# A change to a kernel

A Trainium2 kernel in Tile for eight cores. Each change is traced through the code before it is run; then its result is given, and at the end why.

## The inputs

From the reference program:

~~~python
D_MODEL = 1024
BATCH = 1
SEQ = 256
DEPTH = 2
CTX_LEN = 256
GRID_W = 64
EPS = 1e-6
A_HEADS = 4
A_QK = 128
A_V = 256
A_WIDTH = A_HEADS * A_V
A_CHUNK = 64
F_BIAS_LO = 3.0
F_BIAS_HI = 6.0
B_HEADS = 8
B_QK = 64
B_V = 128
B_WIDTH = B_HEADS * B_V
B_QBLOCK = 128
ROPE_AXIS_DIM = B_QK // 2
ROPE_THETA = 10000.0
C_GROUPS = 4
C_GROUP_DIM = 256
C_WIDTH = C_GROUPS * C_GROUP_DIM
N_BRANCH = 3
COL_SIZES = (
    A_HEADS * A_QK, A_HEADS * A_QK, A_WIDTH, 4 * A_HEADS, A_WIDTH, A_WIDTH,
    B_HEADS * 2 * B_QK, B_HEADS * 2 * B_QK, B_WIDTH, B_WIDTH,
    C_WIDTH, C_WIDTH,
    N_BRANCH * D_MODEL,
)
D_IN = 2 * A_HEADS * A_QK + 3 * A_WIDTH + 4 * A_HEADS + 4 * B_HEADS * B_QK + 2 * B_WIDTH + 2 * C_WIDTH + N_BRANCH * D_MODEL
kernel_name = "hybrid_mlstm_diffattn_fourier_prefix_block"
_drawn_inputs = setup_float32
def setup_float32(seed: int = 0) -> dict:
    key = jax.random.key(0)
    ks = jax.random.split(key, 24)
    f32 = jnp.float32
    nrm = lambda k, shape, s: jax.random.normal(k, shape, f32) * s
    f_base = jnp.linspace(F_BIAS_LO, F_BIAS_HI, A_HEADS, dtype=f32)
    zeros_h = jnp.zeros((A_HEADS,), f32)
    b_if = jnp.concatenate([zeros_h, f_base, zeros_h, f_base])[None, :] + nrm(ks[8], (DEPTH, 4 * A_HEADS), 0.1)
    return {
        "x": nrm(ks[0], (BATCH, SEQ, D_MODEL), 1.0),
        "c": nrm(ks[1], (BATCH, D_MODEL), 1.0),
        "ctx": nrm(ks[2], (BATCH, CTX_LEN, D_MODEL), 1.0),
        "c_ctx": nrm(ks[3], (D_MODEL,), 1.0),
        "norm_w": 1.0 + nrm(ks[4], (DEPTH, D_MODEL), 0.02),
        "w_ada": nrm(ks[5], (DEPTH, D_MODEL, 3 * D_MODEL), 0.5 * D_MODEL ** -0.5),
        "b_ada": nrm(ks[6], (DEPTH, 3 * D_MODEL), 0.02),
        "w_in": nrm(ks[7], (DEPTH, D_MODEL, D_IN), D_MODEL ** -0.5),
        "b_if": b_if,
        "a_norm_w": 1.0 + nrm(ks[9], (DEPTH, A_WIDTH), 0.02),
        "q_norm_w": 1.0 + nrm(ks[10], (DEPTH, B_QK), 0.02),
        "k_norm_w": 1.0 + nrm(ks[11], (DEPTH, B_QK), 0.02),
        "lambda_q1": nrm(ks[12], (DEPTH, B_QK), 0.1),
        "lambda_k1": nrm(ks[13], (DEPTH, B_QK), 0.1),
        "lambda_q2": nrm(ks[14], (DEPTH, B_QK), 0.1),
        "lambda_k2": nrm(ks[15], (DEPTH, B_QK), 0.1),
        "subln_w": 1.0 + nrm(ks[16], (DEPTH, B_V), 0.02),
        "w_a_out": nrm(ks[17], (DEPTH, A_WIDTH, D_MODEL), A_WIDTH ** -0.5),
        "w_b_out": nrm(ks[18], (DEPTH, B_WIDTH, D_MODEL), B_WIDTH ** -0.5),
        "w_c_out": nrm(ks[19], (DEPTH, C_WIDTH, D_MODEL), C_WIDTH ** -0.5),
        "w_out": nrm(ks[20], (DEPTH, D_MODEL, D_MODEL), D_MODEL ** -0.5),
    }
def setup_float32(seed=0):
    import zlib
    import numpy as np
    out = dict(_drawn_inputs(seed))
    spreads = {}
    factors = {'norm_w': 8.0,
     'b_ada': 2.995,
     'a_norm_w': 8.0,
     'q_norm_w': 8.0,
     'k_norm_w': 8.0,
     'lambda_q1': 8.0,
     'lambda_k1': 6.671,
     'lambda_q2': 6.597,
     'lambda_k2': 8.0,
     'subln_w': 8.0}
    for name, (base, spread) in spreads.items():
        noise = np.random.default_rng([zlib.crc32(name.encode()), seed]).standard_normal(out[name].shape)
        drawn = base * np.exp(spread * noise) if base else spread * noise
        out[name] = jnp.asarray(drawn.astype(out[name].dtype))
    for name, factor in factors.items():
        out[name] = (out[name] * factor).astype(out[name].dtype)
    return out
def setup_inputs():
    return {k: jnp.asarray(v).astype(jnp.bfloat16) for k, v in setup_float32(0).items()}
~~~

## The kernel

This version passes the check below. Parts that the changes do not touch are left out, as marked.

~~~python
import math
import einops
import ml_dtypes
import numpy as np
import concourse.bass as bass
from concourse import mybir
F32 = mybir.dt.float32
F16 = mybir.dt.float16
BF = mybir.dt.bfloat16
I32 = mybir.dt.int32
ALU = mybir.AluOpType
ACT = mybir.ActivationFunctionType
AX = mybir.AxisListType
EPS = 1e-6
GROUPS = [list(range(8))]
O_AQ, O_AK, O_AV, O_AG, O_AO, O_AZ = 0, 512, 1024, 2048, 2064, 3088
O_BQ, O_BK, O_BV, O_BZ, O_CU, O_CZ, O_MG = 4112, 5136, 6160, 7184, 8208, 9232, 10256
def input_shard_spec():
    s = ("core_a", "core_b", "hbm")
    return {
        "w_a_out": (None, None, s),
        "w_b_out": (None, None, s),
        "w_c_out": (None, None, s),
        "w_out": (None, None, s),
        "a_norm_w": (None, s),
        "w_ada": (None, None, s),
        "b_ada": (None, s),
    }
def _consts():
# ... lines 30 to 44 left out
    C, S = np.cos(ang) / 16, np.sin(ang) / 16
# ... lines 46 to 55 left out
class _Tile:
    def __init__(self, pool, shape, dt, name, tag, bufs, dyn, psum):
        self.pool, self.shape, self.dt, self.name, self.tag, self.bufs = pool, shape, dt, name, tag, bufs
        self.dyn, self.psum = dyn, psum
        self.real, self.ops, self.acc = None, [], []
        n = int(np.prod(shape[1:]))
        self.sh = np.broadcast_to(np.arange(n).reshape([1] + list(shape[1:])), shape)
    def __getitem__(self, i):
        return _AP(self, [], self.sh, self.dt)[i]
class _AP:
    def __init__(self, root, chain, sh, dt):
        self.root, self.chain, self.sh, self.dt = root, chain, sh, dt
    def _n(self, op, sh, dt=None):
        return _AP(self.root, self.chain + [op], sh, dt or self.dt)
    def __getitem__(self, i):
        t = i if isinstance(i, tuple) else (i,)
        u = tuple(slice(0, x.size) if isinstance(x, bass.DynSlice) else x for x in t)
        return self._n(("__getitem__", (i,), {}), self.sh[u])
    def rearrange(self, pat, **kw):
        return self._n(("rearrange", (pat,), kw), einops.rearrange(self.sh, pat, **kw))
    def unsqueeze(self, a):
        return self._n(("unsqueeze", (a,), {}), np.expand_dims(self.sh, a))
    def to_broadcast(self, shape):
        return self._n(("to_broadcast", (shape,), {}), np.broadcast_to(self.sh, shape))
    def bitcast(self, dt):
        return self._n(("bitcast", (dt,), {}), self.sh, dt)
    def span(self):
        x = self.sh[:1]
        return int(x.min()), int(x.max())
    def free(self):
        return int(np.prod(self.sh.shape[1:]))
    def get(self):
        r = self.root
        if r.real is None:
# ... lines 90 to 94 left out
            r.real = r.pool.tile(r.shape, r.dt, **kw)
# ... lines 96 to 101 left out
class _Pool:
    def __init__(self, rec, pool, bufs=1, dyn=False, psum=False):
        self.rec, self.pool, self.bufs, self.dyn, self.psum = rec, pool, bufs, dyn, psum
    def tile(self, shape, dt, name, tag=None, bufs=None):
        t = _Tile(self.pool, list(shape), dt, name, tag or name, bufs, self.dyn, self.psum)
        self.rec.add_tile(t, bufs or self.bufs)
        return t
# ... lines 109 to 111 left out
    def __init__(self, rec, eng, nc_eng):
        self.rec, self.eng, self.e = rec, eng, nc_eng
    def __getattr__(self, meth):
        def f(*a, **kw):
            return self.rec.add(self.eng, self.e, meth, a, kw)
        return f
def _aps(a, kw):
    outs, ins = [], []
    for i, x in enumerate(a):
        if isinstance(x, _AP):
            (outs if i == 0 else ins).append(x)
    for k, x in kw.items():
        if isinstance(x, _AP):
            (outs if k in ("out", "accum_out") else ins).append(x)
    return outs, ins
class _Rec:
    SERVES = {"exp": ("exp", "both"), "tanh": ("exp",), "ln": ("ln", "both"), "pre": ("both",)}
    LAT = {"PE": 130, "ACT": 190, "DVE": 130, "POOL": 150, "SP": 0}
# ... lines 130 to 142 left out
    def add_tile(self, t, bufs):
        key = (id(t.pool), t.tag)
        t.key = key
        t.prev = None
        if t.dyn:
            self.caps[key] = bufs
            return
        l = self.tags.setdefault(key, [])
        if len(l) >= bufs:
            t.prev = l[-bufs]
        l.append(t)
# ... lines 154 to 210 left out
    def add(self, eng, e, meth, a, kw):
        after = kw.pop("after", ())
# ... lines 213 to 222 left out
        if meth == "dma_start":
# ... lines 224 to 227 left out
            if outs:
# ... lines 229 to 232 left out
                def run():
                    op.hold = e.dma_start(**{k: r(v) for k, v in kw.items()})
                    if prev is not None:
                        self.tc.add_manual_dep(op.hold.ins if hasattr(op.hold, "ins") else op.hold, (prev.hold.ins if hasattr(prev.hold, "ins") else prev.hold).name,
                                               mybir.DependencyInfo(mybir.DependencyClass.Sync, mybir.DependencyReason.DATA), reason="queue depth")
# ... lines 238 to 257 left out
        def run():
            d, s = dst.get(), src.get()
            with tc.collective(replica_groups=GROUPS, shared_outs=[d], sems=1, stream=stream) as c:
                (rv,) = c.sems
                c.remote_dma_broadcast_einops(d, s, remote_sem=rv, repeat=pat)
                c.wait_inc(rv, 16, acquire=[d])
        op.run = run
        self._link(op, [dst], [src])
    def gap(self, o, s):
        return 0 if (s.eng == o.eng and (o.eng == "PE" or (o.eng == "SP" and s is not o.dep))) else o.lat
    def schedule(self):
# ... lines 269 to 271 left out
        for o in ops:
            o.npred = len(o.preds)
            for q in o.preds:
                q.succs.append(o)
        wire = lambda o: (650 if o.kind == "ag" else 0) + o.nbytes / (350.0 if o.kind == "ag" or getattr(o, "wide", False) else 180.0)
        for o in reversed(ops):
            o.prio = max([s.prio + self.gap(o, s) + (0 if s.eng == o.eng == "SP" and s is not o.dep else wire(o)) for s in o.succs] + [wire(o)]) + o.cost
            o.prio = max(o.prio, o.bonus) + o.extra + (1250 if o.kind == "dma" else 0)
        engs = ("PE", "ACT", "DVE", "POOL", "SP")
        free = dict.fromkeys(engs, 0.0)
# ... lines 282 to 303 left out
        while len(done) < len(ops):
            while unsched[up] in done:
                up += 1
            top = unsched[up].prio
            best = None
            for e in engs:
# ... lines 310 to 313 left out
                for o in cs:
                    r = max(o.ready, free[e])
                    ok = True
                    for t in o.tiles:
                        if t.dyn and t not in open_:
                            s = slots[t.key]
                            if not s:
                                ok = False
                                break
                            r = max(r, min(s))
                            if t.psum and sum(x <= r for x in s) <= 2 and o.prio < top - 4000:
                                ok = False
                                break
                    if ok:
                        lst.append((r, o))
                if not lst:
                    continue
                t0 = min(r for r, _ in lst)
                r, o = max(((r, o) for r, o in lst if r <= t0 + 40), key=lambda z: z[1].prio - (1300 if (z[1].tab and tab not in self.SERVES[z[1].tab]) else 0))
                if best is None or r < best[0]:
                    best = (r, o)
# ... lines 335 to 339 left out
            for t in o.tiles:
                if t.dyn and t not in open_:
                    s = slots[t.key]
                    ok = [x for x in s if x <= r]
                    ok = max(ok) if ok else min(s)
                    if t.psum and e == "PE" and t.dt == F32 and t.shape[0] == 128 and int(np.prod(t.shape[1:])) >= 128:
                        ok, warm = min(s), t
                        since = max(ok, free[e])
                    s.remove(ok)
                    open_.add(t)
            c = o.cost
            if e == "PE":
                t = since if warm is not None else r
                w = min(256, int(np.prod(warm.shape[1:]))) if warm is not None else 0
                while t > 24000 and t + 250 < r:
                    n = int((t + 8600) / 3413.33)
                    while tick < n:
                        streak = streak + 1 if count >= 3060 else 0
                        count = 0.0
# ... lines 359 to 362 left out
                n = int((r + 8600) / 3413.33)
                while tick < n:
                    streak = streak + 1 if count >= 3060 else 0
                    count = 0.0
# ... lines 367 to 369 left out
                count += o.cols[0]
            if o.tab and tab not in self.SERVES[o.tab]:
                c += 1300
                tab = self.SERVES[o.tab][0]
            free[e] = r + c
            if e == "PE": self.pe.append((o, r, c))
            if o.nbytes:
                st = max(free[e] + (1250 if o.kind == "dma" else 0), dma_free)
                dma_free = st + wire(o)
                o.fin = dma_free
# ... lines 380 to 386 left out
            for t in o.tiles:
                left[t] -= 1
                tend[t] = max(tend.get(t, 0), o.fin + o.lat)
                if left[t] == 0 and t.dyn:
                    slots[t.key].append(tend[t])
            for s in o.succs:
                s.ready = max(s.ready, free[e] if (s.eng == e == "SP" and s is not o.dep) else o.fin + self.gap(o, s))
                s.npred -= 1
                if s.npred == 0:
                    cand[s.eng].append(s)
        self.span = max(o.fin for o in ops)
        import collections as _c
        mm = _c.OrderedDict()
        for r, o in [z for z in out if not isinstance(z[1], tuple)]:
# ... lines 401 to 404 left out
            else:
                mm[k][2] = max(mm[k][2], o.fin); mm[k][3] += o.cost
        for n, a, b, c in mm.values(): print("MODEL", n, a, b, c)
        print("MODELSPAN", self.span)
        for o, r, c in self.pe: print("MPE", r, c, self.outs_of[o].name)
        return [o for _, o in out]
    def pad(self, tile, n):
        o = tile[:]
        if len(tile.shape) == 3:
            o = o.rearrange("p a b -> p (a b)")
        lhsT, rhs = self.padding
        self.nc.tensor.matmul(o[:, 0:n].get(), lhsT=lhsT.get(), rhs=rhs[:, 0:n].get(), start=True, stop=True)
    def emit(self):
        order = self.schedule()
        E = mybir.EngineType
        with self.tc.manual_schedule(engines={E.PE, E.Activation, E.DVE, E.Pool, E.SP}):
            for o in order:
                if isinstance(o, tuple):
                    self.pad(*o)
                else:
                    o.run()
def kernel(tc, ins, outs):
    with tc.sbuf_pool(name="cst", bufs=1) as cp, tc.sbuf_pool(name="wts", bufs=1) as wp, \
            tc.sbuf_pool(name="wk", bufs=1) as kp, tc.sbuf_pool(name="rot", bufs=2) as rp, \
            tc.psum_pool(name="ps", bufs=8) as pp:
        K = _Kernel(tc, ins, outs, cp, wp, kp, rp, pp)
        K.run()
        K.rec.padding = (K.id16b[:], K.neg[:])
        with tc.nc.allow_non_contiguous_dma(reason="small columns"):
            K.rec.emit()
class _Kernel:
    def __init__(self, tc, ins, outs, cp, wp, kp, rp, pp):
        self.tc, self.nc, self.ins, self.outs = tc, tc.nc, ins, outs
        nc = self.nc
        self.rec = R = _Rec(tc)
        self.cp, self.wp, self.kp = _Pool(R, cp), _Pool(R, wp), _Pool(R, kp)
        self.rp, self.pp = _Pool(R, rp, 2, True), _Pool(R, pp, 8, True, True)
        self.V, self.A, self.G = _Eng(R, "DVE", nc.vector), _Eng(R, "ACT", nc.scalar), _Eng(R, "POOL", nc.gpsimd)
        self.T, self.SY = _Eng(R, "PE", nc.tensor), _Eng(R, "SP", nc.sync)
        self.pid = nc.partition_id()
        self.head = self.pid // 2
        self.par = self.pid % 2
    def ps(self, shape, dt=F32):
        return self.pp.tile(shape, dt, name="ps", tag="ps")
    def stt(self, out, in0, sc, in1, op0, op1, **kw):
        return self.V.scalar_tensor_tensor(out, in0, sc, in1, op0, op1, **kw)
    def f1k(self):
        return self.rp.tile([128, 256], F32, name="f1k", tag="f1k", bufs=6)
    def rsqrt(self, dst, v, n, nm):
        V, stt = self.V, self.stt
        if n <= 2:
            self.G.tensor_tensor(dst, v, self.mh[:, 0:n], ALU.pow)
            return
        t = self.rp.tile([128, 16], I32, name="nwt_i")
        y = self.rp.tile([128, 16], F32, name="nwt_y")
        a = self.rp.tile([128, 16], F32, name="nwt_a")
        V.tensor_scalar(t[:, :n], v.bitcast(I32), 1, None, ALU.logical_shift_right)
        V.tensor_scalar(y[:, :n].bitcast(I32), t[:, :n], -1.0, 1597463007.0, ALU.mult, ALU.add)
        for it in range(2):
            o = dst if it == 1 else y[:, :n]
            stt(a[:, :n], y[:, :n], -0.5, y[:, :n], ALU.mult, ALU.mult)
            V.tensor_tensor(a[:, :n], a[:, :n], v, ALU.mult)
            stt(o, a[:, :n], 1.5, y[:, :n], ALU.add, ALU.mult)
    def allgather(self, dst, src, stream, pat="R p f -> S p R f", extra=0):
        self.rec.extra = extra
        self.rec.add_ag(dst, src, stream, pat)
        self.rec.extra = 0
    def load_late(self, l, part):
        src = self.ins["w_in"][l].rearrange("(k p) c -> p k c", p=128)
        for nm, off in (("cz", O_CZ), ("bz", O_BZ), ("az", O_AZ), ("ao", O_AO), ("mg2", O_MG + 2048), ("mg1", O_MG + 1024), ("mg0", O_MG))[4 * part:4 + 3 * part]:
            t = self.wp.tile([128, 8, 128], BF, name=f"w_{nm}{l}")
            self.SY.dma_start(out=t[:], in_=src[:, :, bass.ds(self.pid * 128 + off, 128)])
            self.W[l][nm] = t
    def load_w(self, l, mid=None):
        nc, SY, wp, ins, pid, head = self.nc, self.SY, self.wp, self.ins, self.pid, self.head
        src = ins["w_in"][l].rearrange("(k p) c -> p k c", p=128)
        W = {}
        def one(nm, offs):
            t = wp.tile([128, 8, 128 * len(offs)], BF, name=f"w_{nm}{l}", tag=f"w_{nm}{l}")
            for i, off in enumerate(offs):
                SY.dma_start(out=t[:, :, i * 128:(i + 1) * 128], in_=src[:, :, bass.ds(off, 128)])
            W[nm] = t
        qk = wp.tile([128, 8, 260], BF, name=f"w_qk{l}")
        g = wp.tile([128, 8, 16], BF, name=f"w_g16{l}")
# ... lines 489 to 503 left out
        t = wp.tile([128, 8, 256], BF, name=f"w_cu{l}")
# ... lines 505 to 507 left out
    def load_consts(self):
        nc, SY, cp, kp, ins, pid, par, dr = self.nc, self.SY, self.cp, self.kp, self.ins, self.pid, self.par, self.dr
        anw = cp.tile([128, 2], BF, name="anw")
        sub = cp.tile([128, 2], BF, name="sub")
        f32 = cp.tile([128, 642], F32, name="c_f32")
        SY.dma_start(out=f32[:], in_=dr["f32"][:, :])
        self.tri = f32[:, 0:384]
        self.rope = f32[:, 384:640].rearrange("p (a i x) -> p a i x", a=2, i=2)
        prm = {}
        for key, n in (("q_norm_w", 64), ("k_norm_w", 64), ("lambda_q1", 64), ("lambda_k1", 64), ("lambda_q2", 64), ("lambda_k2", 64), ("b_if", 16)):
            t = cp.tile([128, 2, n], BF, name="b_" + key)
            SY.dma_start(out=t[:], in_=ins[key].rearrange("(o l) c -> o l c", o=1).to_broadcast([128, 2, n]))
            prm[key] = t
        self.rm = f32[0:8, 640:642]
        sel = cp.tile([72, 1024], F16, name="c_sel")
        SY.dma_start(out=sel[:], in_=dr["sel"][:, :])
        self.sel = sel
        self.r3 = cp.tile([72, 128], BF, name="r3")
        self.G.memset(self.r3[:], 0.0)
        self.neg = cp.tile([128, 256], BF, name="neg16")
        SY.dma_start(out=self.neg[:], in_=dr["neg"][:, :])
        f16 = cp.tile([128, 1152], F16, name="c_f16")
# ... lines 530 to 532 left out
        self.ch = cp.tile([128, 4, 128], F16, name="c_ch")
# ... lines 534 to 538 left out
        self.xo = kp.tile([128, 4, 128], BF, name="xo", tag="D12")
        SY.dma_start(out=self.xo[:, 0:2, :], in_=ins["ctx"][0].rearrange("(t p) d -> p t d", p=128)[:, :, bass.ds(pid * 128, 128)])
        SY.dma_start(out=self.xo[:, 2:4, :], in_=ins["x"][0].rearrange("(t p) d -> p t d", p=128)[:, :, bass.ds(pid * 128, 128)])
    def gate_on(self, nm, ap):
        t = self.cp.tile([128, 2], ap.dt, name="on_" + nm)
        self.SY.dma_start(out=t[:], in_=ap)
    def load_wo(self, l):
        t = self.wp.tile([128, 4, 8, 128], BF, name=f"wo{l}")
        for i, nm in enumerate(("w_c_out", "w_b_out", "w_a_out", "w_out")):
            self.SY.dma_start(out=t[:, i, :, :], in_=self.ins[nm][l].rearrange("(k p) c -> p k c", p=128))
        self.WO[l] = t
    def load_ada(self, l):
        w = self.wp.tile([128, 8, 384], BF, name=f"wada{l}", tag="wada")
        src = self.ins["w_ada"][l].rearrange("(p k) c -> p k c", k=8)
        for h in range(2):
            self.SY.dma_start(out=w[:, 4 * h:4 * h + 4, :], in_=src[:, 4 * h:4 * h + 4, :])
        self.wada[l] = w
    def loads(self):
        nc, SY, cp, kp, ins, pid, par = self.nc, self.SY, self.cp, self.kp, self.ins, self.pid, self.par
# ... lines 558 to 561 left out
        self.mh = cp.tile([128, 2], F32, name="mh")
        self.G.memset(self.mh[:], -0.5)
        self.cc2 = cp.tile([128, 2, 8], BF, name="cc2")
        SY.dma_start(out=self.cc2[:, 0, :], in_=ins["c"][0].rearrange("(p k) -> p k", k=8))
        SY.dma_start(out=self.cc2[:, 1, :], in_=ins["c_ctx"][:].rearrange("(p k) -> p k", k=8))
        self.bada = cp.tile([128, 2, 3], BF, name="bada")
        nw16 = cp.tile([16, 128], BF, name="nw16")
        SY.dma_start(out=nw16[:], in_=ins["norm_w"].rearrange("l (k p) -> (l k) p", p=128))
        self.nw16 = nw16
        id32 = cp.tile([128, 128], F32, name="id32")
        SY.dma_start(out=id32[:], in_=dr["id32"][:, :])
        self.id32 = id32
        self.xt = []
        for nm, i in (("ctx", 0), ("x", 1)):
            t = kp.tile([128, 2, 1024], BF, name=f"xt{i}", tag=f"yaA{i}")
# ... lines 577 to 587 left out
    def cond_pre(self):
        V, A, cp = self.V, self.A, self.cp
        cf = cp.tile([128, 2, 8], F32, name="cf")
        V.tensor_copy(cf[:], self.cc2[:])
        th = cp.tile([128, 2, 8], F32, name="cth")
        A.activation(th[:], cf[:], ACT.Tanh, scale=0.5)
        self.tanh_end = th[:]
        self.stt(th[:], th[:], 1.0, cf[:], ALU.add, ALU.mult)
        V.tensor_scalar(th[:], th[:], 0.5, None, ALU.mult)
        sc4 = cp.tile([128, 8, 4], F16, name="sc4")
        V.tensor_copy(sc4[:, :, 0:2], th[:].rearrange("p j k -> p k j"))
        V.tensor_tensor(sc4[:, :, 2:4], th[:].rearrange("p j k -> p k j"), sc4[:, :, 0:2], ALU.subtract)
        self.sc4 = sc4
        self.badaf = cp.tile([128, 2, 3], F32, name="badaf")
        V.tensor_copy(self.badaf[:], self.bada[:])
        self.nwf = cp.tile([128, 2, 8], F32, name="nwf")
        nwc = cp.tile([16, 128], F32, name="nwc")
        V.tensor_copy(nwc[:], self.nw16[:])
        pn = self.ps([128, 16])
        self.T.transpose(pn[:], nwc[:], self.id32[0:16, 0:16])
        V.tensor_copy(self.nwf[:].rearrange("p l k -> p (l k)"), pn[:])
        self.AB, self.GT, self.own = [None] * 2, [None] * 2, [None] * 2
    def cond(self, l):
        V, cp, T = self.V, self.cp, self.T
# ... lines 612 to 615 left out
        mt = cp.tile([128, 3, 2], F32, name="mt")
        own = cp.tile([128, 3, 2], F32, name=f"own{l}")
# ... lines 618 to 620 left out
        g = cp.tile([128, 8, 3, 2], F32, name=f"ada{l}")
# ... lines 622 to 625 left out
        ab = cp.tile([128, 8, 4], F32, name=f"ab{l}")
# ... lines 627 to 630 left out
        gt = cp.tile([128, 2], F32, name=f"gt{l}")
        V.tensor_scalar(gt[:], flat[:, bass.ds(self.pid * 2 + 32, 2)], 0.5, None, ALU.mult)
        self.GT[l] = gt
    def small_params(self, l):
        V, A, G, cp, rp, P_, stt = self.V, self.A, self.G, self.cp, self.rp, self.prm, self.stt
        li = 0.8 - 0.6 * math.exp(-0.3 * l)
        pr = cp.tile([128, 2, 64], F32, name="lampr")
        G.tensor_tensor(pr[:, 0, :], P_["lambda_q1"][:, l, :], P_["lambda_k1"][:, l, :], ALU.mult)
        G.tensor_tensor(pr[:, 1, :], P_["lambda_q2"][:, l, :], P_["lambda_k2"][:, l, :], ALU.mult)
        sm = cp.tile([128, 2], F32, name="lamsm")
        V.tensor_reduce(sm[:], pr[:], AX.X, ALU.add)
        ex = cp.tile([128, 2], F32, name="lamex")
        A.activation(ex[:], sm[:], ACT.Exp)
        lm = cp.tile([128, 4], F32, name=f"lam{l}")
        lam = cp.tile([128, 2], F32, name="lamv")
# ... lines 646 to 651 left out
        P = {"lm": lm}
        wq = cp.tile([128, 2, 2, 64], F32, name="wqk")
# ... lines 654 to 657 left out
        ws = cp.tile([128, 4, 64], F32, name="wqs")
# ... lines 659 to 661 left out
        cw = cp.tile([128, 2, 4, 64], F32, name="cw")
        sw = cp.tile([128, 2, 4, 64], F32, name="sw")
# ... lines 664 to 667 left out
        aw = cp.tile([128, 2], F32, name=f"aw{l}")
# ... lines 669 to 671 left out
        bif = cp.tile([128, 4], F32, name=f"bif{l}")
# ... lines 673 to 675 left out
    def h0_stats(self):
        V, A, kp, rp = self.V, self.A, self.kp, self.rp
        self.dhl = []
        for H in range(2):
            ssq = kp.tile([128, 2], F32, name=f"ssq{H}")
            scr2 = kp.tile([128, 2, 1024], BF, name=f"scr{H}", tag=f"ycA{H}")
# ... lines 682 to 688 left out
            rstd = kp.tile([128, 2], F32, name=f"rstd{H}")
            self.rsqrt(rstd[:], ssq[:], 2, "x")
            d = kp.tile([128, 2, 2, 128], BF, name=f"dhl{H}", tag=f"D1{H}")
            for j in range(2):
                d32 = rp.tile([128, 128], F32, name="d32")
# ... lines 694 to 697 left out
    def h0(self):
        V, A, G, T, kp = self.V, self.A, self.G, self.T, self.kp
        self.hhi = [[None] * 8, [None] * 8]
        self.hlo = [[None] * 8, [None] * 8]
        AB = self.AB[0]
        for H in range(2):
            q = 1 - H
            lo8 = kp.tile([128, 8, 256], F16, name=f"hlo{H}", tag=f"ybA{H}")
            for k in range(8):
# ... lines 707 to 710 left out
                hi = kp.tile([128, 256], F16, name=f"hhi{H}{k}")
# ... lines 712 to 717 left out
    def residual0(self):
        id16b = self.cp.tile([128, 128], BF, name="id16b")
        self.id16b = id16b
        self.V.tensor_copy(id16b[:], self.id32[:])
    def xres0(self):
        self.xres = []
        for H in range(2):
            p = self.ps([128, 256], BF)
            for j in range(2):
                self.T.transpose(p[:, j * 128:(j + 1) * 128], self.xo[:, H * 2 + j, :], self.id16b[:])
            t = self.kp.tile([128, 256], F32, name=f"xres{H}")
            self.A.copy(t[:], p[:])
            self.xres.append(t)
    def h1(self, H):
        V, A, T, kp, rp = self.V, self.A, self.T, self.kp, self.rp
        xall, ssqa = self.xall[H], self.ssqa[H]
        sq1 = kp.tile([128, 2], F32, name=f"ssq{H}")
        V.tensor_reduce(sq1[:], ssqa[:].rearrange("p r f -> p f r"), AX.X, ALU.add)
        V.tensor_scalar(sq1[:], sq1[:], 1.0 / 1024, EPS, ALU.mult, ALU.add)
        rstd = kp.tile([128, 2], F32, name=f"rstd{H}")
        self.rsqrt(rstd[:], sq1[:], 2, "x")
        rb = self.ps([128, 256])
        for j in range(2):
            d32 = rp.tile([128, 128], F32, name="d32")
# ... lines 742 to 744 left out
        rbs = kp.tile([128, 256], F32, name=f"rbs{H}", tag=f"y2{H}")
        A.copy(rbs[:], rb[:])
        for k in range(8):
            u = self.f1k()
            (self.G if k in (3, 5, 7) else V).tensor_tensor(u[:], xall[:, k, :], rbs[:], ALU.mult)
            hi = kp.tile([128, 256], F16, name=f"hhi{H}{k}")
# ... lines 751 to 754 left out
            self.hhi[H][k] = hi
    def proj_tok(self, p, i, w, lo=False):
        H, c = i // 2, slice((i % 2) * 128, (i % 2) * 128 + 128)
        for k in range(8):
            self.T.matmul(p, lhsT=self.hhi[H][k][:, c], rhs=w(k), start=k == 0, stop=(k == 7 and not lo))
        if lo:
            for k in range(8):
                self.T.matmul(p, lhsT=self.hlo[H][k][:, c], rhs=w(k), start=False, stop=k == 7)
    def proj_T(self, l, name, H, lo=False):
        p = self.ps([128, 256])
        w = self.W[l][name]
        for k in range(8):
            self.T.matmul(p[:], lhsT=w[:, k, :], rhs=self.hhi[H][k][:], start=k == 0, stop=(k == 7 and not lo))
        if lo:
            for k in range(8):
                self.T.matmul(p[:], lhsT=w[:, k, :], rhs=self.hlo[H][k][:], start=False, stop=k == 7)
        return p
    def qk_gates(self, l, H):
        V, A, G, T, kp, rp = self.V, self.A, self.G, self.T, self.kp, self.rp
        W, P = self.W[l], self.P[l]
        first = l == 0
        L = self.L
        if H == 0:
            L["gat"] = kp.tile([128, 2, 8], F32, name="gat")
# ... lines 779 to 784 left out
        sqb = kp.tile([128, 2, 4], F32, name=f"sqb{H}")
# ... lines 786 to 788 left out
        for j in range(2):
# ... lines 790 to 802 left out
            t = kp.tile([128, 256], F32, name=f"qk32{i}")
# ... lines 804 to 810 left out
        rsb = kp.tile([128, 2, 4], F32, name=f"rsb{H}")
        self.rsqrt(rsb[:].rearrange("p j g -> p (j g)"), sb, 8, "b")
        dtq = F32 if first else F16
        idq = self.id32 if first else self.id16
        pT = self.ps([128, 2, 256], dtq)
        for j in range(2):
            r1 = self.f1k()
            o = kp.tile([128, 256], dtq, name=f"qkn{j}")
# ... lines 819 to 827 left out
            V.tensor_tensor(o[:, c].rearrange("p (g x) -> p g x", x=64), r1[:, c].rearrange("p (g x) -> p g x", x=64),
                            rsb[:, j, g0:4].unsqueeze(2).to_broadcast([128, ng, 64]), ALU.mult)
            for a in range(g0 // 2, 2):
                T.transpose(pT[:, a, j * 128:(j + 1) * 128], o[:, a * 128:(a + 1) * 128], idq[:])
        a0 = g0 // 2
        hi = kp.tile([128, 2, 256], F16, name=f"qkh{H}")
        A.copy(hi[:, a0:2, :], pT[:, a0:2, :])
        L["qkh"][H] = hi
        if first:
            lo = kp.tile([128, 2, 256], F16, name=f"qkl{H}")
            V.tensor_tensor(lo[:], pT[:], hi[:], ALU.subtract)
            L["qkl"][H] = lo
    def akq(self, l, H):
        V, A, kp = self.V, self.A, self.kp
        first, L = l == 0, self.L
        for nm, sc in (("ak", 1.0), ("aq", 128 ** -0.5)):
            if H == 0 and nm == "aq" and not first:
                continue
            p = self.proj_T(l, nm, H, lo=first)
            hi = kp.tile([128, 256], F16, name=f"{nm}h{H}")
            A.activation(hi[:], p[:], ACT.Copy, scale=sc)
            L[f"{nm}h{H}"] = hi
            if first:
                lo = kp.tile([128, 256], F16, name=f"{nm}l{H}")
                self.stt(lo[:], p[:], sc, hi[:], ALU.mult, ALU.subtract)
                L[f"{nm}l{H}"] = lo
    def vals(self, l, H):
        p = self.ps([128, 2, 256])
        for j in range(2):
            self.proj_tok(p[:, j, :], H * 2 + j, lambda k: self.W[l]["v"][:, k, :])
        t = self.kp.tile([128, 2, 2, 129], F16, name=f"vt{H}")
        self.A.copy(t[:, :, :, 0:128], p[:].rearrange("p j (a x) -> p j a x", a=2))
        self.G.memset(t[:, :, 0, 128:129], 1.0)
        self.L[f"vt{H}"] = t
    def gates(self, l):
        V, A, G, T, kp, stt = self.V, self.A, self.G, self.T, self.kp, self.stt
        tri, id32, rm = self.tri, self.id32, self.rm
        L = self.L
        ig, fg = L["gat"][:, 0, :], L["gat"][:, 1, :]
        A.preload_act_table_set("natural_log_exp_and_others", after=[self.tanh_end])
        na = kp.tile([128, 8], F32, name="g_na")
        stt(na[:], fg, -1.0, fg, ALU.mult, ALU.min)
        ex = kp.tile([128, 8], F32, name="g_ex")
        A.activation(ex[:], na[:], ACT.Exp)
        A.activation(ex[:], ex[:], ACT.Ln, bias=1.0)
        lf = kp.tile([128, 2, 4], F32, name="g_lf")
        stt(lf[:].rearrange("p d j -> p (d j)"), fg, 0.0, ex[:], ALU.min, ALU.subtract)
        pre = kp.tile([128, 2, 4], F32, name="g_pre")
        G.memset(pre[:, :, 0:1], 0.0)
        V.tensor_copy(pre[:, :, 1:2], lf[:, :, 0:1])
        V.tensor_tensor(pre[:, :, 2:3], lf[:, :, 0:1], lf[:, :, 1:2], ALU.add)
        V.tensor_tensor(pre[:, :, 3:4], pre[:, :, 2:3], lf[:, :, 2:3], ALU.add)
        pb = self.ps([128, 8])
        for d in range(2):
            T.matmul(pb[:, d * 4:d * 4 + 4], lhsT=tri[:, d * 128:(d + 1) * 128], rhs=lf[:, d, :], start=True, stop=False)
            T.matmul(pb[:, d * 4:d * 4 + 4], lhsT=tri[:, 256:384], rhs=pre[:, d, :], start=False, stop=True)
        bc = kp.tile([128, 2, 8], F32, name="g_bc")
        V.tensor_tensor(bc[:, 0, :], ig, pb[:], ALU.subtract)
        V.tensor_copy(bc[:, 1, :], pb[:])
        pt = self.ps([8, 256])
        T.transpose(pt[:, 0:128], bc[:, 0, :], id32[:])
        T.transpose(pt[:, 128:256], bc[:, 1, :], id32[:])
        cr = kp.tile([8, 256], F32, name="g_cr")
        V.tensor_copy(cr[:], pt[:])
        m1 = kp.tile([8, 128], F32, name="g_m1")
        m2 = kp.tile([8, 128], F32, name="g_m2")
        V.tensor_tensor_scan(m1[:], cr[:, 0:128], cr[:, 0:128], -3.0e38, ALU.max, ALU.max)
        V.tensor_tensor_scan(m2[:, ::-1], cr[:, 0:128][:, ::-1], cr[:, 0:128][:, ::-1], -3.0e38, ALU.max, ALU.max)
        pm = self.ps([8, 16])
        T.transpose(pm[0:1, 0:8], m1[:, 127:128], id32[0:8, 0:8])
        px = kp.tile([1, 2, 4], F32, name="g_px")
        tm = pm[0:1, 0:8].rearrange("p (d j) -> p d j", d=2)
        G.memset(px[:, :, 0:1], -3.0e38)
        V.tensor_copy(px[:, :, 1:2], tm[:, :, 0:1])
        V.tensor_tensor(px[:, :, 2:3], px[:, :, 1:2], tm[:, :, 1:2], ALU.max)
        V.tensor_tensor(px[:, :, 3:4], px[:, :, 2:3], tm[:, :, 2:3], ALU.max)
        pm2 = self.ps([8, 1])
        T.matmul(pm2[:], lhsT=px[:].rearrange("p d j -> p (d j)"), rhs=id32[0:1, 0:1], start=True, stop=True)
        V.tensor_scalar(m1[:], m1[:], rm[:, 0:1], None, ALU.mult)
        stt(m1[:], m2[:], rm[:, 1:2], m1[:], ALU.mult, ALU.add)
        V.tensor_scalar(m1[:], m1[:], pm2[:], -1.0, ALU.max, ALU.mult)
        rr = kp.tile([8, 128], F32, name="g_r")
        V.tensor_tensor(rr[:], m1[:], cr[:, 128:256], ALU.min)
        q1 = kp.tile([8, 128], BF, name="g_q1")
        q2 = kp.tile([8, 128], BF, name="g_q2")
        e1 = kp.tile([8, 128], F32, name="g_e1")
        r3 = self.r3
        V.tensor_copy(q1[:], rr[:])
        V.tensor_tensor(e1[:], rr[:], q1[:], ALU.subtract)
        A.copy(r3[0:8, :], q1[:])
        V.tensor_copy(q2[:], e1[:])
        A.copy(r3[32:40, :], q2[:])
        V.tensor_tensor(r3[64:72, :], e1[:], q2[:], ALU.subtract)
        pr = self.ps([128, 8])
        T.transpose(pr[:], rr[:], id32[0:8, 0:8])
        flo = kp.tile([128, 8], F32, name="g_fl")
        V.tensor_tensor(flo[:], pr[:], bc[:, 1, :], ALU.subtract)
        A.activation(flo[:], flo[:], ACT.Exp)
        L["flo"], L["ct"] = flo, bc[:, 0, :]
    def decay(self, l, H):
        A, T, kp, L = self.A, self.T, self.kp, self.L
# ... lines 929 to 931 left out
        for d in range(2):
            for j in range(2):
                x = d * 4 + H * 2 + (j ^ d)
                s = slice(j * 128, (j + 1) * 128)
                T.matmul(dg[:, d, s], lhsT=sel[:, x * 128:(x + 1) * 128], rhs=self.r3[:], start=True, stop=False)
                T.matmul(dg[:, d, s], lhsT=self.id16b[:], rhs=self.neg[:, d * 128:(d + 1) * 128], start=False, stop=True)
        for d in range(2):
            for j in range(2):
                if H == 0 and j == d:
                    continue
                x = d * 4 + H * 2 + (j ^ d)
                s = slice(j * 128, (j + 1) * 128)
                T.matmul(rb[:, d, s], lhsT=sel[:, x * 128:(x + 1) * 128], rhs=self.r3[:], start=True, stop=True)
        D = {}
        for js in range(2 * H + 2):
            t = kp.tile([128, 2, 256], F16, name=f"D{H}{js}")
# ... lines 948 to 960 left out
    def mlstm(self, l, H):
        V, A, G, T, kp, rp, L, stt = self.V, self.A, self.G, self.T, self.kp, self.rp, self.L, self.stt
        first = l == 0
        D = L[f"D{H}"]
        for js in range(2 * H + 2):
            hs, s = js // 2, slice((js % 2) * 128, (js % 2) * 128 + 128)
            p = self.ps([128, 256])
            T.matmul(p[:], lhsT=L[f"akh{hs}"][:, s], rhs=L[f"aqh{H}"][:], start=True, stop=not first)
            if first:
                T.matmul(p[:], lhsT=L[f"akh{hs}"][:, s], rhs=L[f"aql{H}"][:], start=False, stop=False)
                T.matmul(p[:], lhsT=L[f"akl{hs}"][:, s], rhs=L[f"aqh{H}"][:], start=False, stop=True)
            t = D[js]
            if hs < H:
                V.tensor_tensor(t[:], t[:], p[:].unsqueeze(1).to_broadcast([128, 2, 256]), ALU.mult)
            else:
                j = js % 2
                V.tensor_tensor(t[:, j, :], t[:, j, :], p[:], ALU.mult)
                V.tensor_tensor(t[:, 1 - j, s], t[:, 1 - j, s], p[:, s], ALU.mult)
        ssa = kp.tile([128, 2], F32, name=f"ssa{H}")
        hs_ = []
        for j in range(2):
# ... lines 982 to 988 left out
            rd = rp.tile([128, 2], F32, name="rden")
# ... lines 990 to 992 left out
            h = kp.tile([128, 128], F32, name=f"ha{H}{j}")
            A.activation(h[:], p[:, 0, 0:128], ACT.Copy, scale=rd[:, 0:1])
            stt(h[:], p[:, 1, 0:128], rd[:, 1:2], h[:], ALU.mult, ALU.add)
            scr = rp.tile([128, 128], F32, name="scr3")
            A.activation(scr[:], h[:], ACT.Square, accum_out=ssa[:, j:j + 1])
            hs_.append(h)
        sga = kp.tile([128, 8, 2], F32, name=f"sga{H}")
        self.allgather(sga[:], ssa[:], "ss")
        L[f"ha{H}"], L[f"sga{H}"] = hs_, sga
    def a_out(self, l, H):
        V, A, T, kp, rp, L, stt = self.V, self.A, self.T, self.kp, self.rp, self.L, self.stt
# ... lines 1004 to 1009 left out
        ssa = kp.tile([128, 2], F32, name=f"ssp{H}")
        V.tensor_reduce(ssa[:], sga[:, bass.ds(self.head * 2, 2), :].rearrange("p r f -> p f r"), AX.X, ALU.add)
        V.tensor_scalar(ssa[:], ssa[:], 1.0 / 256, EPS, ALU.mult, ALU.add)
        rsa = kp.tile([128, 2], F32, name=f"rsa{H}")
        self.rsqrt(rsa[:], ssa[:], 2, "a")
        pT = self.ps([128, 256], F16)
        for j in range(2):
            on = rp.tile([128, 128], F16, name="on")
            V.tensor_scalar(on[:], L[f"ha{H}"][j][:], rsa[:, j:j + 1], None, ALU.mult)
            T.transpose(pT[:, j * 128:(j + 1) * 128], on[:], self.id16)
        y = kp.tile([128, 256], F16, name=f"yaT{H}")
        stt(y[:], pT[:], self.P[l]["aw"][:, 0:1], sza[:], ALU.mult, ALU.mult)
        L[f"ya{H}"] = self.gather(y, f"yaA{H}", "sa")
    def silu2(self, l, name, H):
        p = self.proj_T(l, name, H)
        th = self.f1k()
        self.A.activation(th[:], p[:], ACT.Tanh, scale=0.5)
        o = self.kp.tile([128, 256], F16, name=f"s_{name}{H}")
        self.stt(o[:], th[:], 1.0, p[:], ALU.add, ALU.mult)
        return o
    def gather(self, y, tag, stream, extra=0):
        big = self.kp.tile([128, 8, 256], F16, name=tag, tag=tag)
        self.allgather(big[:], y[:], stream, extra=extra)
        return big
    def attn_tile(self, l, H, j, o):
        V, A, T, kp, rp, L = self.V, self.A, self.T, self.kp, self.rp, self.L
# ... lines 1036 to 1038 left out
        sm = rp.tile([128, 2], F32, name="sm")
        es = []
        for m in range(2):
# ... lines 1042 to 1050 left out
            mx = rp.tile([128, 1], F32, name="mx", bufs=4)
            V.tensor_reduce(mx[:], p[:, 0:n], AX.X, ALU.max, negate=True)
            e = kp.tile([128, n], F16, name=f"P{H}{j}{m}")
            A.activation(e[:], p[:, 0:n], ACT.Exp, bias=mx[:], accum_out=sm[:, m:m + 1])
            es.append(e)
        cf = rp.tile([128, 2], F32, name="cf")
        V.reciprocal(cf[:], sm[:])
        V.tensor_tensor(cf[:], cf[:], lm[:, 0:2], ALU.mult)
        dg = rp.tile([128, 2, 128], F16, name="dgB")
# ... lines 1060 to 1065 left out
        wts = rp.tile([128, 512], F16, name="wts")
# ... lines 1067 to 1069 left out
    def attn(self, l, H):
        V, A, T, kp, rp, L, P = self.V, self.A, self.T, self.kp, self.rp, self.L, self.P[l]
        ssb = kp.tile([128, 2], F32, name=f"ssb{H}")
        os_ = []
        for j in range(2):
            o = self.ps([128, 128])
            self.attn_tile(l, H, j, o[:])
            ob = kp.tile([128, 128], F32, name=f"ob{H}{j}")
            V.tensor_copy(ob[:], o[:])
            scr = rp.tile([128, 128], F32, name="scr3")
# ... lines 1080 to 1083 left out
        rso = kp.tile([128, 2], F32, name=f"rso{H}")
        self.rsqrt(rso[:], ssb[:], 2, "o")
        pT = self.ps([128, 256], F16)
        for j in range(2):
            on = rp.tile([128, 128], F16, name="on")
            V.tensor_scalar(on[:], os_[j][:], rso[:, j:j + 1], None, ALU.mult)
            T.transpose(pT[:, j * 128:(j + 1) * 128], on[:], self.id16)
        y = kp.tile([128, 256], F16, name=f"ybT{H}")
        self.stt(y[:], pT[:], P["aw"][:, 1:2], szb[:], ALU.mult, ALU.mult)
        L[f"yb{H}"] = self.gather(y, f"ybA{H}", "sb", 2500 if H else 0)
    def fourier(self, l, H):
        V, A, T, kp, rp, L = self.V, self.A, self.T, self.kp, self.rp, self.L
# ... lines 1096 to 1098 left out
        cut = kp.tile([128, 2, 256], F16, name=f"cut{H}")
        A.copy(cut[:], p[:])
        zs = []
        for d in range(2):
# ... lines 1103 to 1105 left out
            z = kp.tile([128, 512], F16, name=f"czz{d}")
# ... lines 1107 to 1113 left out
        y = kp.tile([128, 256], F16, name=f"ycT{H}")
        self.stt(y[:], sz[:], 0.5, yc[:], ALU.mult, ALU.mult)
        L[f"yc{H}"] = self.gather(y, f"ycA{H}", "sc", 5000 if H else 0)
    def merge(self, l, H):
        V, A, T, kp, rp, L, stt = self.V, self.A, self.T, self.kp, self.rp, self.L, self.stt
        thm = {}
        for i in (2, 1, 0):
            p = self.proj_T(l, f"mg{i}", H)
            t = kp.tile([128, 256], F16, name=f"thm{H}{i}")
# ... lines 1123 to 1125 left out
        y2 = kp.tile([128, 256], F32, name=f"y2{H}")
        y2h = kp.tile([128, 256], F16, name=f"y2h{H}")
# ... lines 1128 to 1139 left out
        if l == 1:
# ... lines 1141 to 1144 left out
            f = kp.tile([128, 2, 128], F32, name="xf", tag="D01")
            ob = kp.tile([128, 2, 128], BF, name="obf", tag="P010")
            V.tensor_tensor(f[:], p[:], self.gate_row[:].unsqueeze(1).to_broadcast([128, 2, 128]), ALU.mult)
            V.tensor_tensor(ob[:], f[:], self.xtok[:], ALU.add)
            oa = kp.tile([128, 2, 8, 128], BF, name="oall", tag="ybA1")
# ... lines 1150 to 1156 left out
        xn = kp.tile([128, 256], F32, name=f"xnew{l}{H}")
        stt(xn[:], p[:], gt[:, q:q + 1], self.xres[H][:], ALU.mult, ALU.add)
        if True:
# ... lines 1160 to 1164 left out
            so = kp.tile([128, 2], F32, name=f"sso{H}")
            self.so1 = so
            V.tensor_copy(so[:], pq[:])
            sa = kp.tile([128, 8, 2], F32, name=f"ssqa{H}")
            self.allgather(sa[:], so[:], "sq", extra=3000)
            xh = kp.tile([128, 256], F16, name=f"xh{H}")
# ... lines 1171 to 1174 left out
    def final_prep(self):
        pf = self.ps([128, 2, 128])
        for j in range(2):
            self.T.transpose(pf[:, j, :], self.xres[1][:, j * 128:(j + 1) * 128], self.id32[:])
        self.xtok = self.kp.tile([128, 2, 128], F32, name="xtok", tag="D00")
        self.A.copy(self.xtok[:], pf[:])
        dg = self.kp.tile([128, 128], F32, name="gdiag", tag="P001")
        self.V.tensor_scalar(dg[:], self.id32[:], self.GT[1][:, 0:1], None, ALU.mult)
        pg = self.ps([128, 128])
        self.T.matmul(pg[:], lhsT=self.tri[:, 256:384], rhs=dg[:], start=True, stop=True)
        self.gate_row = self.kp.tile([128, 128], F32, name="gate_row", tag="P000")
        self.A.copy(self.gate_row[:], pg[:])
# ... lines 1187 to 1247 left out
~~~

## The check

Each version is built for the chip and then run in the instruction-level simulator with its race detector on. The run must end, and the outputs must be finite and agree with the reference within bounds. A version can fail by a data race, a semaphore race, a deadlock, NaN or inf, wrong values, a read of memory that it has not written, or a refusal by the build. The simulator fills memory that was never written with NaN and refuses most reads of bytes that still belong to an earlier tile. Tile gives a tile its slot at its first write; tiles of one tag take their slots in the order in which the code first writes them, while other ready work may be reordered; a deadlock over slots is found when the kernel is built. The race detector takes semaphore waits and drains, with what follows from them, as order. Queue order serves between TensorE's matmuls and transposes, except in the row-tile case below; on another engine it does not order a compute instruction's write after an earlier compute instruction's read, whatever the distance. It also counts as data races, when nothing orders them, two engines on one PSUM bank and 32-partition quadrant, reads included; two matmuls from different row tiles of one tiling mode into one bank and quadrant; and two Pool instructions in which different Q7 cores both read or both write the same 16 partitions, the cores being counted from each operand's start partition. A wait on an engine's compute instruction covers its earlier compute instructions. Most reads of SBUF or PSUM bytes last written under another tensor's name are refused, padding included.

## Change 1, to the kernel above

~~~diff
--- before.py
+++ after.py
@@ -351,7 +351,7 @@
             if e == "PE":
                 t = since if warm is not None else r
                 w = min(256, int(np.prod(warm.shape[1:]))) if warm is not None else 0
-                while t > 24000 and t + 250 < r:
+                while t > 24000 and t + 700 < r:
                     n = int((t + 8600) / 3413.33)
                     while tick < n:
                         streak = streak + 1 if count >= 3060 else 0
@@ -522,6 +522,12 @@
         sel = cp.tile([72, 1024], F16, name="c_sel")
         SY.dma_start(out=sel[:], in_=dr["sel"][:, :])
         self.sel = sel
+        self.keep = cp.tile([128, 10], F32, name="keep")
+        self.cap = cp.tile([1, 8], F32, name="cap")
+        for t, x, y in ((self.keep, 1.0, 0.0), (self.cap, 3.0e38, -3.0e38)):
+            self.G.memset(t[:], x)
+            h = t.shape[1] // 2
+            self.G.memset(t[:, 0:h + 1:h], y)
         self.r3 = cp.tile([72, 128], BF, name="r3")
         self.G.memset(self.r3[:], 0.0)
         self.neg = cp.tile([128, 256], BF, name="neg16")
@@ -870,39 +876,32 @@
         ex = kp.tile([128, 8], F32, name="g_ex")
         A.activation(ex[:], na[:], ACT.Exp)
         A.activation(ex[:], ex[:], ACT.Ln, bias=1.0)
-        lf = kp.tile([128, 2, 4], F32, name="g_lf")
-        stt(lf[:].rearrange("p d j -> p (d j)"), fg, 0.0, ex[:], ALU.min, ALU.subtract)
-        pre = kp.tile([128, 2, 4], F32, name="g_pre")
-        G.memset(pre[:, :, 0:1], 0.0)
-        V.tensor_copy(pre[:, :, 1:2], lf[:, :, 0:1])
-        V.tensor_tensor(pre[:, :, 2:3], lf[:, :, 0:1], lf[:, :, 1:2], ALU.add)
-        V.tensor_tensor(pre[:, :, 3:4], pre[:, :, 2:3], lf[:, :, 2:3], ALU.add)
+        lf = kp.tile([128, 2, 5], F32, name="g_lf")
+        G.memset(lf[:, :, 0:1], 0.0)
+        stt(lf[:, :, 1:5], fg.rearrange("p (d j) -> p d j", d=2), 0.0, ex[:].rearrange("p (d j) -> p d j", d=2), ALU.min, ALU.subtract)
+        pre = kp.tile([128, 2, 5], F32, name="g_pre")
+        V.tensor_tensor_scan(pre[:].rearrange("p d j -> p (d j)"), self.keep[:], lf[:].rearrange("p d j -> p (d j)"), 0.0, ALU.mult, ALU.add)
         pb = self.ps([128, 8])
         for d in range(2):
-            T.matmul(pb[:, d * 4:d * 4 + 4], lhsT=tri[:, d * 128:(d + 1) * 128], rhs=lf[:, d, :], start=True, stop=False)
-            T.matmul(pb[:, d * 4:d * 4 + 4], lhsT=tri[:, 256:384], rhs=pre[:, d, :], start=False, stop=True)
+            T.matmul(pb[:, d * 4:d * 4 + 4], lhsT=tri[:, d * 128:(d + 1) * 128], rhs=lf[:, d, 1:5], start=True, stop=False)
+            T.matmul(pb[:, d * 4:d * 4 + 4], lhsT=tri[:, 256:384], rhs=pre[:, d, 0:4], start=False, stop=True)
         bc = kp.tile([128, 2, 8], F32, name="g_bc")
         V.tensor_tensor(bc[:, 0, :], ig, pb[:], ALU.subtract)
         V.tensor_copy(bc[:, 1, :], pb[:])
-        pt = self.ps([8, 256])
-        T.transpose(pt[:, 0:128], bc[:, 0, :], id32[:])
-        T.transpose(pt[:, 128:256], bc[:, 1, :], id32[:])
-        cr = kp.tile([8, 256], F32, name="g_cr")
-        V.tensor_copy(cr[:], pt[:])
+        cr = self.ps([8, 256])
+        T.transpose(cr[:, 0:128], bc[:, 0, :], id32[:])
+        T.transpose(cr[:, 128:256], bc[:, 1, :], id32[:])
         m1 = kp.tile([8, 128], F32, name="g_m1")
         m2 = kp.tile([8, 128], F32, name="g_m2")
         V.tensor_tensor_scan(m1[:], cr[:, 0:128], cr[:, 0:128], -3.0e38, ALU.max, ALU.max)
         V.tensor_tensor_scan(m2[:, ::-1], cr[:, 0:128][:, ::-1], cr[:, 0:128][:, ::-1], -3.0e38, ALU.max, ALU.max)
         pm = self.ps([8, 16])
         T.transpose(pm[0:1, 0:8], m1[:, 127:128], id32[0:8, 0:8])
-        px = kp.tile([1, 2, 4], F32, name="g_px")
-        tm = pm[0:1, 0:8].rearrange("p (d j) -> p d j", d=2)
-        G.memset(px[:, :, 0:1], -3.0e38)
-        V.tensor_copy(px[:, :, 1:2], tm[:, :, 0:1])
-        V.tensor_tensor(px[:, :, 2:3], px[:, :, 1:2], tm[:, :, 1:2], ALU.max)
-        V.tensor_tensor(px[:, :, 3:4], px[:, :, 2:3], tm[:, :, 2:3], ALU.max)
+        px = kp.tile([1, 8], F32, name="g_px")
+        G.memset(px[:, 0:1], -3.0e38)
+        V.tensor_tensor_scan(px[:, 1:8], pm[0:1, 0:7], self.cap[:, 1:8], -3.0e38, ALU.max, ALU.min)
         pm2 = self.ps([8, 1])
-        T.matmul(pm2[:], lhsT=px[:].rearrange("p d j -> p (d j)"), rhs=id32[0:1, 0:1], start=True, stop=True)
+        T.matmul(pm2[:], lhsT=px[:], rhs=id32[0:1, 0:1], start=True, stop=True)
         V.tensor_scalar(m1[:], m1[:], rm[:, 0:1], None, ALU.mult)
         stt(m1[:], m2[:], rm[:, 1:2], m1[:], ALU.mult, ALU.add)
         V.tensor_scalar(m1[:], m1[:], pm2[:], -1.0, ALU.max, ALU.mult)
~~~

### Trace

1. Hunks in order.
- `schedule`: the warm-up threshold goes from `t + 250 < r` to `t + 700 < r`.
- `load_consts`: new SBUF tiles `keep` [128,10] F32 and `cap` [1,8] F32, each with two Pool memsets.
- `gates`, first part: `g_lf` and `g_pre` become [128,2,5]; a Pool memset of column 0 of `lf`; three DVE ops become one scan; the `pb` matmul slices move.
- `gates`, second part: the SBUF tile `g_cr` and its copy go; `cr` is now the PSUM tile [8,256].
- `gates`, third part: `g_px` becomes [1,8], filled by a memset and one scan over `pm[0:1, 0:7]` and `cap[:, 1:8]`.

2. Threshold. The larger number makes the while loop run less often. `pad` writes into a tile before its own group opens, with `start=True, stop=True`. Fewer pads drop no data that anybody reads. Part of that loop is left out; the printed condition can only reduce its trips. Closed.

3. `keep` and `cap`. For `keep`, `h = 5` and `t[:, 0:6:5]` names columns 0 and 5. So `keep` = 0,1,1,1,1,0,1,1,1,1. For `cap`, `h = 4` and `0:5:4` names columns 0 and 4: those hold -3.0e38, the others 3.0e38. Both values fit fp32. Each pair of memsets starts at partition 0, so the same Q7 core writes the same partitions, and the two overlapping writes go through Tile's write-after-write tracking. `_Tile` has `shape`, so `t.shape[1]` resolves. The growth is 40 + 32 bytes plus padding, less the removed 1 KiB `g_cr`; no space question.

4. `lf`. Who writes all ten columns? The Pool memset writes `lf[:, :, 0:1]`, flat columns 0 and 5. The `stt` writes `lf[:, :, 1:5]`, flat 1–4 and 6–9. `fg` is [128,8], and the rearrange to (2,4) matches the output; `ex` likewise. The scan reads all ten after two writers on two engines, and Tile places a semaphore for each. No unwritten byte is read.

5. First scan. With state = (data0 op0 state) op1 data1, mult then add, start 0: col 0 = 0·0+0 = 0; col 1 = l0; col 2 = l0+l1; col 3 = l0+l1+l2; col 4 = the full sum; col 5 = 0·sum+0 = 0; col 6 = l0'; cols 7 and 8 = two and three terms. The matmul reads `pre[:, d, 0:4]` = 0, l0, l0+l1, l0+l1+l2. The removed code gave the same four values. `lf[:, d, 1:5]` is the old `lf[:, d, :]`. Both scan inputs are SBUF at partition 0, so neither the quadrant rule nor the PSUM rule is touched. Matches.

6. `px` scan. `pm` supplies t0..t6, `cap[:, 1:8]` supplies big, big, big, -3.0e38, big, big, big. Max then min: px1 = t0, px2 = max(t0,t1), px3 = max(t0..t2), px4 = min(…, -3.0e38) = -3.0e38, px5 = t4, px6 = max(t4,t5), px7 = max(t4..t6). px0 comes from the memset. The old code had px[1,1] = t4, so the indices agree. One input is PSUM, the other SBUF; legal on that count. `pm[0:1, 0:8]` was written by the transpose. The `pm2` matmul takes [1,8] as lhsT, as before in flattened form.

7. `cr` in PSUM: bank life. It is 256 fp32 = 1 KiB, one bank. It now lives from the transposes until `V.tensor_tensor(rr[:], m1[:], cr[:, 128:256], ALU.min)`. Meanwhile `pm` and then `pm2` open, so with `cr` two of eight slots are held at a time. Could it deadlock? The work from `cr` to `rr` needs only one further slot at a time; the scheduler waits for slots by `slots[t.key]`. After its two transposes, `cr` is read only by DVE; PE then writes `pm` and `pm2` in other banks. Padding requires `t.shape[0] == 128`, so it never lands on `cr`. No bank conflict is visible.

8. `cr` in PSUM: operands. `V.tensor_tensor_scan(m1[:], cr[:, 0:128], cr[:, 0:128], -3.0e38, ALU.max, ALU.max)` now has both tensor inputs in PSUM, and so has the reversed `m2` scan. Is that legal? The Trainium skill's page on PSUM says a VectorE instruction may take at most one tensor input from PSUM, and that a second one is read as zeros with no error from the chip. Neither input is a pointer scalar, nor is a scan one of the listed exceptions (the match-value pairs). In the earlier version `V.tensor_copy(cr[:], pt[:])` moved the data to SBUF before these scans; that copy is what the change removes. The rule is broken on every schedule, in both layers.

9. What shows if nothing refuses it? With zeros as the second input, m1 becomes max(running max, 0). Later, `rr` = min(-M, b), where b is `cr[:, 128:256]`, the cumulated log forget gate. The `lf` entries are min(f,0) - ln(1+e^-|f|) ≤ 0. Assuming that `tri`, whose contents are unseen, only sums these, b ≤ 0, so min(-max(M,0), b) = min(-M, b). The zero clamp would then be absorbed, and finite values would stay right. Wrong values are therefore not the natural symptom; a refusal of the operands is, and otherwise the result could be correct.

10. Remaining reads. `rr` takes `m1` from SBUF and `cr` from PSUM: one PSUM input. `V.tensor_scalar(m1[:], m1[:], pm2[:], …)` uses a pointer scalar, which does not count. The reversed view steps by -1 in whole fp32 elements, aligned. `bc` is still read by `flo` and `ct`; nothing still uses `pt`.

11. Weighing. The arithmetic of both new scans, the masks and the slot use come out right. The one fault is the pair of scans with two PSUM tensor inputs, present on every schedule and met at build, before any run. Whether the builder tests this rule is not printed, and the chip itself is silent, so a pass remains possible because of step 9. The forecast is a refusal of those operands by the build.

Verdict before the run: the build refuses it (chance of passing: 33 in 100).

### Result

The version was refused by the build.

~~~text
AssertionError: tensor_tensor_scan: data0 and data1 cannot both be in PSUM
~~~

## Trying a fix

Step 8 found this fault: `tensor_tensor_scan` takes `cr[:, 0:128]` as data0 and data1, and change 1 made `cr` a PSUM tile. A repair can supply an SBUF data1 neutral under max for both scans; a constant tile of -3.0e38 does so without restoring the copy.

~~~diff
--- before.py
+++ after.py
@@ -525,4 +525,6 @@
         self.keep = cp.tile([128, 10], F32, name="keep")
         self.cap = cp.tile([1, 8], F32, name="cap")
+        self.low = cp.tile([8, 128], F32, name="low")
+        self.G.memset(self.low[:], -3.0e38)
         for t, x, y in ((self.keep, 1.0, 0.0), (self.cap, 3.0e38, -3.0e38)):
             self.G.memset(t[:], x)
@@ -894,6 +896,6 @@
         m1 = kp.tile([8, 128], F32, name="g_m1")
         m2 = kp.tile([8, 128], F32, name="g_m2")
-        V.tensor_tensor_scan(m1[:], cr[:, 0:128], cr[:, 0:128], -3.0e38, ALU.max, ALU.max)
-        V.tensor_tensor_scan(m2[:, ::-1], cr[:, 0:128][:, ::-1], cr[:, 0:128][:, ::-1], -3.0e38, ALU.max, ALU.max)
+        V.tensor_tensor_scan(m1[:], cr[:, 0:128], self.low[:], -3.0e38, ALU.max, ALU.max)
+        V.tensor_tensor_scan(m2[:, ::-1], cr[:, 0:128][:, ::-1], self.low[:], -3.0e38, ALU.max, ALU.max)
         pm = self.ps([8, 16])
         T.transpose(pm[0:1, 0:8], m1[:, 127:128], id32[0:8, 0:8])
~~~

Each scan now has one PSUM input, and the maximum with -3.0e38 leaves the running maximum unchanged in both directions. `low` takes 512 bytes per partition, less than the 1 KiB of the removed `g_cr`. The refusal may have hidden a fault further on: the scan over `pm`, or the longer hold of the `cr` slot up to `rr`. Both look sound in the printed code, so a pass is likely. Chance of passing: 86 in 100.

The patched version passed the check.

The pass confirms that the patched version builds, and that its scans, with `cr` still in PSUM, give values within the bounds; it was not run on a chip. The patch cures the fault: each scan keeps one PSUM input. The copy stays removed, at the price of one more Pool memset and 512 bytes per partition for `low`. No run tested the warm-up threshold or any other hunk alone.

## Why change 1 failed

The rule that decides the case is in the message, and the Trainium skill's page on PSUM states the same limit: a VectorE instruction may take at most one tensor input from PSUM. Before the change, `V.tensor_copy(cr[:], pt[:])` moved the transposed rows into the SBUF tile `g_cr`, so the same two scan lines read SBUF on both inputs.

The trace in hindsight. The forecast was right, and step 8 decided it. The result settles the doubt left in step 11, whether the builder tests the rule: for the two data inputs of `tensor_tensor_scan` it does. Step 9 reasons about zeros as the second input and leans on `tri`, whose contents are left out; no run tested it, since the failing version was not built and the patched version has no second PSUM input. Recounted: `keep` 0 at columns 0 and 5, `cap` -3.0e38 at columns 0 and 4, and both new scans' prefixes agree with the code; the pass of the patched version bears out steps 5 to 7. Step 3's byte count is short: `g_lf` and `g_pre` also grow by 8 bytes per partition each, which changes nothing in its conclusion.

To carry over. When a change removes a PSUM-to-SBUF copy and lets VectorE read the PSUM tile directly, count the PSUM tensor inputs of every later VectorE instruction that names that tile, one operand passed twice included; pointer scalars do not count.
